# Channel-major projections packed two channel blocks per PSUM bank, with PSUM results consumed directly by the elementwise steps (conv branch, gates, merge, MLP up)

A Trainium2 kernel in Tile, reviewed for correctness before it was run.

## The reference

~~~python
import math
import jax, jax.numpy as jnp
from jax import lax
import numpy as np
D_MODEL = 2048
BATCH = 1
SEQ = 256
DEPTH = 1
GRID_W = 64
HEAD_DIM = 128
N_Q_HEADS = 16
N_KV_HEADS = 4
GROUP = N_Q_HEADS // N_KV_HEADS
ATTN_WIDTH = N_Q_HEADS * HEAD_DIM
KV_WIDTH = N_KV_HEADS * HEAD_DIM
CONV_WIDTH = D_MODEL
CONV_K = 3
D_FF = 4 * D_MODEL
Q_BLOCK = 128
ROPE_THETA = 10000.0
RMS_EPS = 1e-6
AXIS_DIM = HEAD_DIM // 2
N_FREQ = AXIS_DIM // 2
IN_SPLITS = (CONV_WIDTH, CONV_WIDTH, CONV_WIDTH, ATTN_WIDTH, KV_WIDTH, KV_WIDTH, D_MODEL, D_MODEL)
IN_WIDTH = sum(IN_SPLITS)
IN_OFFSETS = tuple(int(o) for o in np.cumsum(IN_SPLITS)[:-1])
kernel_name = 'hybrid_shortconv_gqa_axial_encoder'
def rmsnorm(x, g):
    xf = x.astype(jnp.float32)
    y = xf * lax.rsqrt(jnp.mean(xf * xf, axis=-1, keepdims=True) + RMS_EPS)
    return (y * g.astype(jnp.float32)).astype(x.dtype)
def axial_rope_tables(seq_len):
    rows = seq_len // GRID_W
    row_idx = jnp.repeat(jnp.arange(rows, dtype=jnp.int32), GRID_W)
    col_idx = jnp.tile(jnp.arange(GRID_W, dtype=jnp.int32), rows)
    inv_freq = ROPE_THETA ** (-jnp.arange(0, AXIS_DIM, 2, dtype=jnp.float32) / AXIS_DIM)
    ang = jnp.stack([row_idx.astype(jnp.float32)[:, None] * inv_freq,
                     col_idx.astype(jnp.float32)[:, None] * inv_freq], axis=1)
    return jnp.cos(ang), jnp.sin(ang)
def apply_axial_rope(x, cos, sin):
    b, s, h, _ = x.shape
    xr = x.astype(jnp.float32).reshape(b, s, h, 2, 2, N_FREQ)
    x1, x2 = xr[..., 0, :], xr[..., 1, :]
    c, sn = cos[None, :, None], sin[None, :, None]
    out = jnp.stack([x1 * c - x2 * sn, x2 * c + x1 * sn], axis=-2)
    return out.reshape(b, s, h, HEAD_DIM).astype(x.dtype)
def short_conv_mixer(conv_b, conv_c, h_in, w_conv, w_out):
    u = conv_c * h_in
    up = jnp.pad(u, ((0, 0), (1, 1), (0, 0)))
    conv = w_conv[0] * up[:, :-2] + w_conv[1] * up[:, 1:-1] + w_conv[2] * up[:, 2:]
    return (conv_b * conv) @ w_out
def block_gqa(q, k, v):
    b, s, _, _ = q.shape
    nb = s // Q_BLOCK
    scale = 1.0 / math.sqrt(HEAD_DIM)
    qb = (q * scale).reshape(b, nb, Q_BLOCK, N_KV_HEADS, GROUP, HEAD_DIM).transpose(1, 0, 2, 3, 4, 5)
    def one_block(q_blk):
        scores = jnp.einsum('bqkgd,bskd->bkgqs', q_blk, k).astype(jnp.float32)
        p = jax.nn.softmax(scores, axis=-1).astype(v.dtype)
        return jnp.einsum('bkgqs,bskd->bqkgd', p, v)
    o = lax.map(one_block, qb)
    return o.transpose(1, 0, 2, 3, 4, 5).reshape(b, s, ATTN_WIDTH)
def setup_inputs(seed: int = 0) -> dict:
    key = jax.random.key(seed)
    ks = jax.random.split(key, 16)
    f32 = jnp.float32
    nrm = lambda k, shape, scale: jax.random.normal(k, shape, f32) * scale
    gain = lambda k, shape: 1.0 + 0.02 * jax.random.normal(k, shape, f32)
    return {
        'x': jax.random.normal(ks[0], (BATCH, SEQ, D_MODEL), f32),
        'norm_mix_pre': gain(ks[1], (DEPTH, D_MODEL)),
        'w_in': nrm(ks[2], (DEPTH, D_MODEL, IN_WIDTH), D_MODEL ** -0.5),
        'gate_bias': nrm(ks[3], (DEPTH, 2 * D_MODEL), 0.01),
        'conv_w': nrm(ks[4], (DEPTH, CONV_K, CONV_WIDTH), CONV_K ** -0.5),
        'q_norm': gain(ks[5], (DEPTH, HEAD_DIM)),
        'k_norm': gain(ks[6], (DEPTH, HEAD_DIM)),
        'w_out_conv': nrm(ks[7], (DEPTH, CONV_WIDTH, D_MODEL), CONV_WIDTH ** -0.5),
        'w_out_attn': nrm(ks[8], (DEPTH, ATTN_WIDTH, D_MODEL), ATTN_WIDTH ** -0.5),
        'w_merge': nrm(ks[9], (DEPTH, D_MODEL, D_MODEL), D_MODEL ** -0.5),
        'norm_mix_post': gain(ks[10], (DEPTH, D_MODEL)),
        'norm_mlp_pre': gain(ks[11], (DEPTH, D_MODEL)),
        'w_up': nrm(ks[12], (DEPTH, D_MODEL, D_FF), D_MODEL ** -0.5),
        'w_down': nrm(ks[13], (DEPTH, D_FF, D_MODEL), D_FF ** -0.5),
        'norm_mlp_post': gain(ks[14], (DEPTH, D_MODEL)),
    }
def reference(x, norm_mix_pre, w_in, gate_bias, conv_w, q_norm, k_norm, w_out_conv, w_out_attn,
              w_merge, norm_mix_post, norm_mlp_pre, w_up, w_down, norm_mlp_post):
    b, s, _ = x.shape
    cos, sin = axial_rope_tables(s)
    for l in range(DEPTH):
        h = rmsnorm(x, norm_mix_pre[l])
        z = h @ w_in[l]
        conv_b, conv_c, conv_in, q, k, v, g_a, g_b = jnp.split(z, IN_OFFSETS, axis=-1)
        y_a = short_conv_mixer(conv_b, conv_c, conv_in, conv_w[l], w_out_conv[l])
        q = apply_axial_rope(rmsnorm(q.reshape(b, s, N_Q_HEADS, HEAD_DIM), q_norm[l]), cos, sin)
        k = apply_axial_rope(rmsnorm(k.reshape(b, s, N_KV_HEADS, HEAD_DIM), k_norm[l]), cos, sin)
        v = v.reshape(b, s, N_KV_HEADS, HEAD_DIM)
        y_b = block_gqa(q, k, v) @ w_out_attn[l]
        gates = jax.nn.sigmoid(jnp.concatenate([g_a, g_b], axis=-1) + gate_bias[l])
        gate_a, gate_b = jnp.split(gates, 2, axis=-1)
        mixed = (gate_a * y_a + gate_b * y_b) @ w_merge[l]
        x = x + rmsnorm(mixed, norm_mix_post[l])
        h = rmsnorm(x, norm_mlp_pre[l])
        f = jnp.square(jax.nn.relu(h @ w_up[l])) @ w_down[l]
        x = x + rmsnorm(f, norm_mlp_post[l])
    return x
_drawn_inputs = setup_inputs
def setup_inputs(seed=0):
    import zlib
    import numpy as np
    out = dict(_drawn_inputs(seed))
    spreads = {}
    factors = {'gate_bias': 8.0,
     'q_norm': 8.0,
     'k_norm': 8.0,
     'norm_mix_post': 10.395,
     'norm_mlp_pre': 41.999,
     'norm_mlp_post': 56.286}
    for name, (base, spread) in spreads.items():
        noise = np.random.default_rng([zlib.crc32(name.encode()), seed]).standard_normal(out[name].shape)
        drawn = base * np.exp(spread * noise) if base else spread * noise
        out[name] = __import__('jax').numpy.asarray(drawn.astype(out[name].dtype))
    for name, factor in factors.items():
        out[name] = (out[name] * factor).astype(out[name].dtype)
    return out
~~~

## The kernel before

This version passed the check below.

~~~python
import math
from contextlib import ExitStack
import concourse.bass as bass
import concourse.tile as tile
from concourse import mybir
from concourse.masks import make_identity
from concourse._compat import with_exitstack
F32 = mybir.dt.float32
F32R = mybir.dt.float32r
AF = mybir.ActivationFunctionType
ALU = mybir.AluOpType
AX = mybir.AxisListType
P = 128
D = 2048
T = 256
NT = T // P
KT = D // P
CH = 512
HD = 128
NKV = 4
GRP = 4
DFF = 4 * D
EPS = 1e-6
C_CB, C_CC, C_CH, C_Q, C_K, C_V, C_GA, C_GB = 0, 4, 8, 12, 16, 17, 18, 22
@with_exitstack
def trunk_kernel(
    ctx: ExitStack,
    tc: tile.TileContext,
    x: bass.AP,
    xT: bass.AP,
    chan: bass.AP,
    rows: bass.AP,
    heads: bass.AP,
    rope: bass.AP,
    w_in: bass.AP,
    w_oc: bass.AP,
    w_oa: bass.AP,
    w_mg: bass.AP,
    w_up: bass.AP,
    w_dn: bass.AP,
    out: bass.AP,
):
    nc = tc.nc
    KG = 2
    KA = 2
    KD = 2
    RB = 8 // KD
    WB = 8 // KG
    CCB = 3
    END = 2
    LAG = 8 // KG
    WARM = 9
    const = ctx.enter_context(tc.tile_pool(name="const", bufs=1))
    big = ctx.enter_context(tc.tile_pool(name="big", bufs=1))
    wts = ctx.enter_context(tc.tile_pool(name="wts", bufs=WB))
    wk = ctx.enter_context(tc.tile_pool(name="wk", bufs=2))
    sm = ctx.enter_context(tc.tile_pool(name="sm", bufs=2))
    ps_acc = ctx.enter_context(tc.tile_pool(name="ps_acc", bufs=4, space=bass.MemoryType.PSUM))
    ps_tr = ctx.enter_context(tc.tile_pool(name="ps_tr", bufs=2, space=bass.MemoryType.PSUM))
    ps_at = ctx.enter_context(tc.tile_pool(name="ps_at", bufs=2, space=bass.MemoryType.PSUM))
    mixing = ExitStack()
    mx = mixing.enter_context(tc.tile_pool(name="mx", bufs=2))
    def split(src, hi, lo, scale=None):
        if scale is None:
            nc.scalar.copy(hi, src)
            nc.vector.tensor_tensor(lo, src, hi.bitcast(F32), op=ALU.subtract)
        else:
            nc.scalar.activation(hi, src, AF.Copy, scale=scale)
            nc.vector.scalar_tensor_tensor(
                lo, src, scale, hi.bitcast(F32), op0=ALU.mult, op1=ALU.subtract
            )
    def pair(tag):
        both = big.tile([P, 2, KT, T], F32R, tag=tag, name=tag)
        return both[:, 0], both[:, 1], both
    todo = []
    clock = [0]
    count = [0]
    rings = [wts]
    turn = [0]
    def later(delay, fn):
        todo.append((clock[0] + 2 * delay, fn))
    def tick(n=1):
        clock[0] += n * KG
        while True:
            due = [e for e in todo if e[0] <= clock[0]]
            if not due:
                return
            for e in due:
                todo.remove(e)
            for e in due:
                e[1]()
    def flush():
        while todo:
            tick()
    def weights(wv, k0, k1, ahead=None):
        for kd in range(k0, k1, KD):
            raw = wts.tile([P, KD, CH], F32, name="raw", bufs=RB)
            step = KD if not ahead else 1 if kd == k0 else KA
            for kg in range(0, KD, step):
                if ahead:
                    ahead(kd + kg, step)
                nc.sync.dma_start(raw[:, kg : kg + step, :], wv[:, kd + kg : kd + kg + step, :])
            for kg in range(0, KD, KG):
                pool = rings[count[0] // WB % len(rings)]
                count[0] += 1
                hi = pool.tile([P, KG, CH], F32R, name="whi")
                lo = pool.tile([P, KG, CH], F32R, name="wlo")
                parts = KG if ahead and kd == k0 else 1
                for g in range(parts):
                    gs = slice(g * KG // parts, (g + 1) * KG // parts)
                    split(raw[:, kg + gs.start : kg + gs.stop, :], hi[:, gs, :], lo[:, gs, :])
                yield kd + kg, hi, lo
    def linear(act, wv, done, k0=0, k1=KT, lag=0, ahead=None):
        ah, al, _ = act
        accs = [ps_acc.tile([P, CH], F32, name="acc") for _ in range(NT)]
        def step(t, k, wh, wl):
            ts_ = slice(t * P, (t + 1) * P)
            for g in range(KG):
                a = k - k0 + g
                first, last = a == 0, a == k1 - k0 - 1
                nc.tensor.matmul(accs[t], lhsT=ah[:, a, ts_], rhs=wh[:, g, :], start=first, stop=False)
                nc.tensor.matmul(accs[t], lhsT=ah[:, a, ts_], rhs=wl[:, g, :], start=False, stop=False)
                nc.tensor.matmul(accs[t], lhsT=al[:, a, ts_], rhs=wh[:, g, :], start=False, stop=last)
            if k + KG == k1:
                done(t, accs[t])
        behind = []
        for gran in weights(wv, k0, k1, ahead):
            behind.append(gran)
            step(0, *gran)
            if len(behind) > lag:
                step(1, *behind.pop(0))
            tick()
        for gran in behind:
            step(1, *gran)
    def linear_channels(act, wv, done):
        both = act[2]
        if len(rings) > 1:
            turn[0] += 1
        pools = ((ps_tr, "tr"), (ps_at, "at")) * 2 if turn[0] % 2 else ((ps_acc, "acc"),) * 4
        accs = [pool.tile([P, 2, T], F32, name=name) for pool, name in pools]
        def step(c, k, wh, wl):
            cs = slice(c * P, (c + 1) * P)
            for g in range(KG):
                a = k + g
                nc.tensor.matmul(accs[c], lhsT=wh[:, g, cs], rhs=both[:, :, a, :], start=a == 0, stop=False)
                nc.tensor.matmul(
                    accs[c][:, 0, :], lhsT=wl[:, g, cs], rhs=both[:, 0, a, :], start=False, stop=a == KT - 1
                )
        end = []
        for gran in weights(wv, 0, KT):
            if gran[0] >= KT - END * KG:
                end.append(gran)
            else:
                for c in range(CH // P):
                    step(c, *gran)
                tick()
        for c in range(CH // P):
            for gran in end:
                step(c, *gran)
            done(c, accs[c])
            if c % 2:
                tick(END // 2)
    def joined(dst, acc):
        with tc.high_priority():
            nc.scalar.copy(dst, acc[:, 1, :])
            nc.vector.tensor_tensor(dst, acc[:, 0, :], dst, op=ALU.add)
    def along_rows(dst, cols):
        rb = ps_at.tile([P, T], F32, name="at")
        ones = wk.tile([P, P], F32, tag="cc", bufs=CCB, name="ones")
        nc.vector.memset(ones, 1.0)
        for t in range(NT):
            diag = wk.tile([P, P], F32, tag="cc", bufs=CCB, name="diag")
            nc.vector.tensor_scalar_mul(diag, ident, cols[t])
            nc.tensor.matmul(rb[:, t * P : (t + 1) * P], lhsT=ones, rhs=diag, start=True, stop=True)
        nc.vector.tensor_copy(dst, rb)
    def bank(n):
        return (ps_tr, "tr") if len(rings) == 1 or n % 2 == 0 else (ps_at, "at")
    def to_channels(src, sink, delay=2):
        def part(c):
            pool, name = bank(c // 2)
            tr = pool.tile([P, 2, T], F32, name=name)
            for i in range(2):
                for t in range(NT):
                    nc.tensor.transpose(
                        tr[:, i, t * P : (t + 1) * P], src[t][:, (c + i) * P : (c + i + 1) * P], ident
                    )
            sink(c, tr)
        for c in range(0, CH // P, 2):
            later(delay + c // 2, lambda c=c: part(c))
    def rsqrt_mean(dst, ss, n):
        ms = sm.tile(list(ss.shape), F32, name="ms")
        nc.vector.tensor_scalar(ms, ss, 1.0 / n, EPS, op0=ALU.mult, op1=ALU.add)
        nc.gpsimd.tensor_tensor(dst, ms, mhalf.broadcast_to(list(ss.shape)), op=ALU.pow)
    def row_squares(dst, src):
        junk = wk.tile([P, CH], F32, tag="cc", bufs=CCB, name="junk")
        nc.scalar.activation(junk, src, AF.Square, accum_out=dst)
    def total(dst, parts):
        s = sm.tile([P, NT], F32, name="tot")
        nc.vector.tensor_reduce(s, parts, axis=AX.X, op=ALU.add)
        rsqrt_mean(dst, s, D)
    zero = mx.tile([P, P], F32, tag="pp", name="zero", bufs=3)
    nc.vector.memset(zero, 0.0)
    with tc.high_priority():
        warm = ps_tr.tile([P, P], F32, name="tr")
        for _ in range(WARM):
            nc.tensor.matmul(warm, lhsT=zero, rhs=zero, start=True, stop=True)
        act = sm.tile([P, 1], F32, name="act")
        nc.scalar.activation(act, zero[:, :1], AF.Square)
    ident = const.tile([P, P], F32, name="ident")
    make_identity(nc, ident)
    mhalf = const.tile([P, 1], F32, name="mhalf")
    nc.vector.memset(mhalf, -0.5)
    ch = const.tile([P, 7, KT], F32, name="ch")
    nc.scalar.dma_start(ch, chan)
    g_pre, g_mlp, cw = ch[:, 0, :], ch[:, 1, :], ch[:, 2:5, :]
    g_bias = ch[:, 5:7, :]
    hT = pair("A")
    def first_operands(k, n):
        xt = mx.tile([P, KA, T], F32, tag="rope", bufs=4, name="xt")
        nc.sync.dma_start(xt[:, :n, :], xT[:, k : k + n, :])
        for i in range(n):
            split(xt[:, i, :], hT[0][:, k + i, :], hT[1][:, k + i, :], scale=g_pre[:, k + i : k + i + 1])
    rstd = const.tile([P, NT], F32, name="rstd")
    norm_row = wk.tile([P, 2, T], F32, name="bias", bufs=1)
    xv = x.rearrange("(t p) d -> p t d", p=P)
    tabs = [mx.tile([P, 2, NT, HD], F32, name=f"tab{i}", bufs=1) for i in range(2)]
    def norm_in():
        ss0 = const.tile([P, NT, 4], F32, name="ss0")
        for j in range(4):
            xj = mx.tile([P, NT, CH], F32, tag="t4", bufs=4, name="xj")
            nc.sync.dma_start(xj, xv[:, :, j * CH : (j + 1) * CH])
            for t in range(NT):
                row_squares(ss0[:, t, j : j + 1], xj[:, t, :])
        total(rstd, ss0)
        along_rows(norm_row[:, 0, :], [rstd[:, t : t + 1] for t in range(NT)])
        nc.vector.tensor_tensor(norm_row[:, 1, :], norm_row[:, 0, :], norm_row[:, 0, :], op=ALU.mult)
    def tables():
        rp = mx.tile([P, 2, NT, HD], F32, tag="pr", bufs=2, name="rp")
        nc.sync.dma_start(rp, rope)
        hg = mx.tile([P, 2, HD], F32, tag="pr", bufs=2, name="hg")
        nc.sync.dma_start(hg, heads.partition_broadcast(P))
        for i, tab in enumerate(tabs):
            for t in range(NT):
                g4 = hg[:, i, :].rearrange("p (a h f) -> p a h f", a=2, h=2)
                nc.vector.tensor_tensor(tab[:, 0, t, :], rp[:, 0, t, :], hg[:, i, :], op=ALU.mult)
                s4 = tab[:, 1, t, :].rearrange("p (a h f) -> p a h f", a=2, h=2)
                r4 = rp[:, 1, t, :].rearrange("p (a h f) -> p a h f", a=2, h=2)
                for h in range(2):
                    nc.vector.tensor_tensor(s4[:, :, h, :], r4[:, :, h, :], g4[:, :, 1 - h, :], op=ALU.mult)
            if i == 0:
                nc.vector.tensor_scalar_mul(tab, tab, 1.0 / math.sqrt(HD))
    def head_norm_rope(w, tab, hi, lo, delay, wait=0, **kw):
        rot = []
        def done(t, acc):
            if wait:
                later(wait + 2 * t, lambda: rotate(t, acc))
            else:
                rotate(t, acc)
        def rotate(t, acc):
            z = mx.tile([P, CH], F32, tag="rope", name="z", bufs=4)
            nc.scalar.activation(z, acc, AF.Copy, scale=rstd[:, t : t + 1])
            sq = mx.tile([P, 4, HD], F32, tag="rope", name="sq", bufs=4)
            nc.vector.tensor_tensor(sq.rearrange("p h f -> p (h f)"), z, z, op=ALU.mult)
            ss = sm.tile([P, 4], F32, name="ss")
            nc.vector.tensor_reduce(ss, sq, axis=AX.X, op=ALU.add)
            rs = sm.tile([P, 4], F32, name="rs")
            rsqrt_mean(rs, ss, HD)
            a = mx.tile([P, CH], F32, tag="rope", name="ra", bufs=4)
            b = sq.rearrange("p h f -> p (h f)")
            nc.vector.tensor_tensor(
                a.rearrange("p (h f) -> p h f", h=4),
                z.rearrange("p (h f) -> p h f", h=4),
                tab[:, 0, t, :].unsqueeze(1).broadcast_to([P, 4, HD]),
                op=ALU.mult,
            )
            z5 = z.rearrange("p (h a r f) -> p h a r f", h=4, a=2, r=2)
            b5 = b.rearrange("p (h a r f) -> p h a r f", h=4, a=2, r=2)
            s5 = tab[:, 1, t, :].rearrange("p (a r f) -> p a r f", a=2, r=2)
            for r in range(2):
                nc.vector.tensor_tensor(
                    b5[:, :, :, r, :],
                    z5[:, :, :, 1 - r, :],
                    s5[:, :, r, :].unsqueeze(1).broadcast_to([P, 4, 2, HD // 4]),
                    op=ALU.mult,
                )
            nc.vector.tensor_tensor(a, a, b, op=ALU.add)
            nc.vector.tensor_tensor(
                a.rearrange("p (h f) -> p h f", h=4),
                a.rearrange("p (h f) -> p h f", h=4),
                rs.unsqueeze(2).broadcast_to([P, 4, HD]),
                op=ALU.mult,
            )
            rot.append(a)
            if t == NT - 1:
                to_channels(rot, lambda c, tr: split(tr, hi[:, c : c + 2, :], lo[:, c : c + 2, :]), delay)
        linear(hT, w, done, **kw)
    kv = big.tile([P, 4, NKV, T], F32R, tag="M", name="kv")
    kh = kv[:, 0]
    kl = kv[:, 1]
    later(9, tables)
    later(11, norm_in)
    head_norm_rope(w_in[C_K], tabs[1], kh, kl, 7, wait=6, ahead=first_operands)
    vh = kv[:, 2].rearrange("p a b -> p (a b)").rearrange("p (t c) -> p t c", t=NT)
    vl = kv[:, 3].rearrange("p a b -> p (a b)").rearrange("p (t c) -> p t c", t=NT)
    linear(
        hT, w_in[C_V], lambda t, acc: split(acc, vh[:, t, :], vl[:, t, :], scale=rstd[:, t : t + 1])
    )
    oT = pair("C")
    yT = pair("B")
    def mm3(acc, a, b, first, last):
        nc.tensor.matmul(acc, lhsT=a[0], rhs=b[0], start=first, stop=False)
        nc.tensor.matmul(acc, lhsT=a[0], rhs=b[1], start=False, stop=False)
        nc.tensor.matmul(acc, lhsT=a[1], rhs=b[0], start=False, stop=last)
    def attention(j):
        qh = mx.tile([P, GRP, T], F32R, tag="t4", bufs=4, name="qh")
        ql = mx.tile([P, GRP, T], F32R, tag="t4", bufs=4, name="ql")
        head_norm_rope(w_in[C_Q + j], tabs[0], qh, ql, 6)
        hs = slice(j * HD, (j + 1) * HD)
        def scores(hp, t, prob):
            ts_ = slice(t * P, (t + 1) * P)
            sc = ps_at.tile([P, 2, T], F32, name="at")
            for i in range(2):
                mm3(sc[:, i, :], (qh[:, hp + i, ts_], ql[:, hp + i, ts_]), (kh[:, j, :], kl[:, j, :]), True, True)
            nmax = sm.tile([P, 2], F32, name="nmax")
            nc.vector.tensor_reduce(nmax, sc, axis=AX.X, op=ALU.max, negate=True)
            pr = mx.tile([P, 2, T], F32, name="pr")
            den = sm.tile([P, 2], F32, name="den")
            for i in range(2):
                nc.scalar.activation(
                    pr[:, i, :], sc[:, i, :], AF.Exp, bias=nmax[:, i : i + 1], accum_out=den[:, i : i + 1]
                )
            rden = sm.tile([P, 2], F32, name="rden")
            nc.vector.reciprocal(rden, den)
            for i in range(2):
                nc.vector.tensor_scalar_mul(pr[:, i, :], pr[:, i, :], rden[:, i : i + 1])
            prob.append(pr)
        def turn(i, prob, pT):
            tr = ps_tr.tile([P, NT, T], F32, name="tr")
            for s in range(NT):
                for t in range(NT):
                    nc.tensor.transpose(tr[:, s, t * P : (t + 1) * P], prob[t][:, i, s * P : (s + 1) * P], ident)
            ph = mx.tile([P, NT, T], F32R, tag="pp", name="ph", bufs=3)
            pl = mx.tile([P, NT, T], F32R, tag="pp", name="pl", bufs=3)
            split(tr, ph, pl)
            pT.append((ph, pl))
        def values(i, pT, ovs):
            if i == 0:
                ovs.append(ps_at.tile([P, 2, T], F32, name="at"))
            ph, pl = pT[i]
            for s in range(NT):
                mm3(ovs[0][:, i, :], (vh[:, s, hs], vl[:, s, hs]), (ph[:, s, :], pl[:, s, :]), s == 0, s == NT - 1)
        def heads_out(hp, ovs):
            h0 = j * GRP + hp
            split(ovs[0], oT[0][:, h0 : h0 + 2, :], oT[1][:, h0 : h0 + 2, :])
        at = 9
        for hp in range(0, GRP, 2):
            prob, pT, ovs = [], [], []
            for t in range(NT):
                later(at + t, lambda hp=hp, t=t, prob=prob: scores(hp, t, prob))
            for i in range(2):
                later(at + 3 + i, lambda i=i, prob=prob, pT=pT: turn(i, prob, pT))
                later(at + 4 + i, lambda i=i, pT=pT, ovs=ovs: values(i, pT, ovs))
            later(at + 5, lambda hp=hp, ovs=ovs: heads_out(hp, ovs))
            at += 5
    def conv(j):
        up = mx.tile([P, 4, T], F32, tag="t4", bufs=4, name="up")
        cv = mx.tile([P, 4, T], F32, tag="t4", bufs=4, name="cv")
        bs = []
        def product(c):
            i2 = slice(c, c + 2)
            nc.vector.tensor_tensor(up[:, i2, :], up[:, i2, :], cv[:, i2, :], op=ALU.mult)
            nc.vector.tensor_tensor(
                up[:, i2, :], up[:, i2, :], norm_row[:, 1, :].unsqueeze(1).broadcast_to([P, 2, T]), op=ALU.mult
            )
        def shifts(i):
            d = j * 4 + i
            nc.vector.tensor_scalar_mul(cv[:, i, :], up[:, i, :], cw[:, 1, d : d + 1])
            for s, to, of in ((0, slice(1, T), slice(0, T - 1)), (2, slice(0, T - 1), slice(1, T))):
                nc.vector.scalar_tensor_tensor(
                    cv[:, i, to], up[:, i, of], cw[:, s, d : d + 1], cv[:, i, to], op0=ALU.mult, op1=ALU.add
                )
            nc.vector.tensor_tensor(cv[:, i, :], cv[:, i, :], norm_row[:, 0, :], op=ALU.mult)
        def inner(c, acc):
            joined(cv[:, c, :], acc)
            if c % 2:
                later(1 + c // 2, lambda: product(c - 1))
                for i in (c - 1, c):
                    later(3 + 2 * i, lambda i=i: shifts(i))
        def outer(c, acc):
            if c % 2 == 0:
                bs.append(wk.tile([P, 2, T], F32, tag="cc", bufs=CCB, name="cc"))
            b = bs[-1]
            joined(b[:, c % 2, :], acc)
            if c % 2:
                later(2 + c // 2, lambda: gated(b, c - 1))
        def gated(b, c):
            nc.vector.tensor_tensor(b, b, cv[:, c : c + 2, :], op=ALU.mult)
            d = j * 4 + c
            split(b, yT[0][:, d : d + 2, :], yT[1][:, d : d + 2, :])
        linear_channels(hT, w_in[C_CC + j], lambda c, acc: joined(up[:, c, :], acc))
        linear_channels(hT, w_in[C_CH + j], inner)
        linear_channels(hT, w_in[C_CB + j], outer)
    for j in range(4):
        attention(j)
        conv(j)
    flush()
    mixing.close()
    wts2 = ctx.enter_context(tc.tile_pool(name="wts2", bufs=WB))
    late = ctx.enter_context(tc.tile_pool(name="late", bufs=1))
    rings.append(wts2)
    def gate(col, j, which):
        g = late.tile([P, 4, T], F32, name="gate")
        def done(c, acc):
            joined(g[:, c, :], acc)
            if c % 2:
                i2 = slice(c - 1, c + 1)
                nc.vector.tensor_tensor(
                    g[:, i2, :], g[:, i2, :], norm_row[:, 0, :].unsqueeze(1).broadcast_to([P, 2, T]), op=ALU.mult
                )
                for i in range(c - 1, c + 1):
                    d = j * 4 + i
                    nc.scalar.activation(g[:, i, :], g[:, i, :], AF.Sigmoid, bias=g_bias[:, which, d : d + 1])
        linear_channels(hT, w_in[col + j], done)
        return g
    m = big.tile([P, KT, T], F32, tag="M", name="m")
    for j in range(4):
        g = gate(C_GA, j, 0)
        def done(c, acc):
            mc = m[:, j * 4 + c, :]
            joined(mc, acc)
            if c % 2:
                m2 = m[:, j * 4 + c - 1 : j * 4 + c + 1, :]
                nc.vector.tensor_tensor(m2, m2, g[:, c - 1 : c + 1, :], op=ALU.mult)
        linear_channels(yT, w_oc[j], done)
    mT = pair("B")
    for j in range(4):
        g = gate(C_GB, j, 1)
        ys = []
        def done(c, acc):
            if c % 2 == 0:
                ys.append(wk.tile([P, 2, T], F32, tag="cc", bufs=CCB, name="cc"))
            y = ys[-1]
            joined(y[:, c % 2, :], acc)
            if c % 2:
                d = j * 4 + c - 1
                nc.vector.tensor_tensor(y, y, g[:, c - 1 : c + 1, :], op=ALU.mult)
                nc.vector.tensor_tensor(y, y, m[:, d : d + 2, :], op=ALU.add)
                split(y, mT[0][:, d : d + 2, :], mT[1][:, d : d + 2, :])
        linear_channels(oT, w_oa[j], done)
    def gain_row(r):
        g = wk.tile([P, CH], F32, name="bias", bufs=1)
        nc.scalar.dma_start(g, rows[r : r + 1, :].partition_broadcast(P))
        return g
    rows1 = const.tile([P, 6], F32, name="rows1")
    def row_rsqrt(parts, t, at):
        s = sm.tile([P, 1], F32, name="s1")
        nc.vector.tensor_reduce(s, parts[:, t, :], axis=AX.X, op=ALU.add)
        r = rows1[:, at : at + 1]
        rsqrt_mean(r, s, D)
        return r
    ss1 = const.tile([P, NT, 4], F32, name="ss1")
    ss2 = const.tile([P, NT, 4], F32, name="ss2")
    xr = big.tile([P, 2, NT, D], F32, tag="A", name="xr")[:, 0]
    nc.scalar.dma_start(xr, xv)
    x2T = pair("C")
    rstd2 = [None] * NT
    mgs = []
    def merged(j):
        g = gain_row(j)
        def done(t, acc):
            if not mgs:
                mgs.append(big.tile([P, NT, D], F32, tag="M", name="mg"))
            mg = mgs[0]
            row_squares(ss1[:, t, j : j + 1], acc)
            nc.vector.tensor_tensor(mg[:, t, j * CH : (j + 1) * CH], acc, g, op=ALU.mult)
            if j == 3:
                residual(t, mg)
        linear(mT, w_mg[j], done, lag=LAG if j == 3 else 0)
    def residual(t, x2):
        r = row_rsqrt(ss1, t, t)
        ts_ = slice(t * P, (t + 1) * P)
        for c in range(4):
            cs = slice(c * CH, (c + 1) * CH)
            nc.vector.scalar_tensor_tensor(x2[:, t, cs], x2[:, t, cs], r, xr[:, t, cs], op0=ALU.mult, op1=ALU.add)
            pool, name = bank(c)
            tr = pool.tile([P, 4, P], F32, name=name)
            for i in range(4):
                d = c * 4 + i
                nc.tensor.transpose(tr[:, i, :], x2[:, t, d * P : (d + 1) * P], ident)
            ds = slice(c * 4, c * 4 + 4)
            n = wk.tile([P, 4, P], F32, tag="cc", bufs=CCB, name="cc")
            nc.vector.tensor_tensor(n, tr, g_mlp[:, ds].unsqueeze(2).broadcast_to([P, 4, P]), op=ALU.mult)
            split(n, x2T[0][:, ds, ts_], x2T[1][:, ds, ts_])
    for j in range(4):
        merged(j)
    x2 = mgs[0]
    rstd2_row = late.tile([P, T], F32, name="rstd2_row")
    def norms():
        for t in range(NT):
            for j in range(4):
                row_squares(ss2[:, t, j : j + 1], x2[:, t, j * CH : (j + 1) * CH])
            rstd2[t] = row_rsqrt(ss2, t, 2 + t)
        along_rows(rstd2_row, rstd2)
    later(6, norms)
    facc = big.tile([P, 2, NT, D], F32, tag="B", name="facc")[:, 0]
    ss3 = const.tile([P, NT, 4], F32, name="ss3")
    outv = out.rearrange("(t p) d -> p t d", p=P)
    def hidden_channels(q, j, fT):
        fs = []
        def done(c, acc):
            if c % 2 == 0:
                fs.append(wk.tile([P, 2, T], F32, tag="cc", bufs=CCB, name="cc"))
            f = fs[-1]
            joined(f[:, c % 2, :], acc)
            if c % 2:
                nc.vector.tensor_tensor(f, f, rstd2_row.unsqueeze(1).broadcast_to([P, 2, T]), op=ALU.mult)
                nc.vector.scalar_tensor_tensor(f, f, 0.0, f, op0=ALU.max, op1=ALU.mult)
                d = j * 4 + c - 1
                split(f, fT[0][:, d : d + 2, :], fT[1][:, d : d + 2, :])
        linear_channels(x2T, w_up[q * 4 + j], done)
    def hidden(q, j, fT):
        fs = []
        def done(t, acc):
            f = wk.tile([P, CH], F32, tag="cc", bufs=CCB, name="cc")
            nc.scalar.activation(f, acc, AF.Relu, scale=rstd2[t])
            nc.vector.tensor_tensor(f, f, f, op=ALU.mult)
            fs.append(f)
        def sink(c, tr):
            d = j * 4 + c
            split(tr, fT[0][:, d : d + 2, :], fT[1][:, d : d + 2, :])
        linear(x2T, w_up[q * 4 + j], done, lag=LAG if q == 0 and j == 0 else 0)
        to_channels(fs, sink)
    before = [None] * NT
    def finish(t, last):
        ms = sm.tile([P, 1], F32, name="ms3")
        nc.vector.scalar_tensor_tensor(ms, ss3[:, t, 3:4], 1.0 / D, before[t], op0=ALU.mult, op1=ALU.add)
        r = sm.tile([P, 1], F32, name="rs3")
        nc.gpsimd.tensor_tensor(r, ms, mhalf, op=ALU.pow)
        for c in range(4):
            js = slice(c * CH, (c + 1) * CH)
            f = facc[:, t, js] if c < 3 else last
            nc.vector.scalar_tensor_tensor(x2[:, t, js], f, r, x2[:, t, js], op0=ALU.mult, op1=ALU.add)
            nc.sync.dma_start(outv[:, t, js], x2[:, t, js])
    def down(q, j, fT):
        js = slice(j * CH, (j + 1) * CH)
        g = gain_row(4 + j) if q == 3 else None
        def done(t, acc):
            fj = facc[:, t, js]
            if q == 0:
                nc.scalar.copy(fj, acc)
                return
            nc.vector.tensor_tensor(fj, acc, fj, op=ALU.add)
            if q < 3:
                return
            row_squares(ss3[:, t, j : j + 1], fj)
            if j < 3:
                nc.vector.tensor_tensor(fj, fj, g, op=ALU.mult)
            else:
                last = wk.tile([P, CH], F32, tag="cc", bufs=CCB, name="cc")
                nc.vector.tensor_tensor(last, fj, g, op=ALU.mult)
                finish(t, last)
            if j == 2:
                s = sm.tile([P, 1], F32, name="s1")
                nc.vector.tensor_reduce(s, ss3[:, t, :3], axis=AX.X, op=ALU.add)
                before[t] = rows1[:, 4 + t : 5 + t]
                nc.vector.tensor_scalar(before[t], s, 1.0 / D, EPS, op0=ALU.mult, op1=ALU.add)
        linear(fT, w_dn[j], done, q * KT, (q + 1) * KT, lag=LAG if q == 3 and j == 3 else 0)
    for q in range(4):
        fT = pair("A")
        for j in range(4):
            if q == 0 and j == 0:
                hidden(q, j, fT)
            else:
                hidden_channels(q, j, fT)
        for j in range(4):
            down(q, j, fT)
def _tiles(w):
    import numpy as np
    k, n = w.shape
    return np.ascontiguousarray(w.reshape(k // P, P, n // CH, CH).transpose(2, 1, 0, 3))
def _rope():
    import numpy as np
    pos = np.arange(T)
    inv = np.float32(10000.0) ** (-np.arange(0, 64, 2, dtype=np.float32) / np.float32(64))
    ang = np.stack([(pos // 64).astype(np.float32)[:, None] * inv, (pos % 64).astype(np.float32)[:, None] * inv], 1)
    c, s = np.cos(ang), np.sin(ang)
    c = np.stack([c, c], 2).reshape(NT, P, HD)
    s = np.stack([-s, s], 2).reshape(NT, P, HD)
    return np.ascontiguousarray(np.stack([c, s]).transpose(2, 0, 1, 3)).astype(np.float32)
def kernel(**inputs):
    import numpy as np
    import concourse.bacc as bacc
    from concourse.bass_utils import run_bass_kernel_spmd
    v = {k: np.asarray(a) for k, a in inputs.items()}
    col = lambda a: a.reshape(KT, P).T
    x = v["x"][0]
    cw = v["conv_w"][0]
    data = {
        "x": np.ascontiguousarray(x),
        "xT": np.ascontiguousarray(x.T.reshape(KT, P, T).transpose(1, 0, 2)),
        "chan": np.ascontiguousarray(
            np.stack(
                [col(a) for a in (v["norm_mix_pre"][0], v["norm_mlp_pre"][0], *cw, *v["gate_bias"][0].reshape(2, D))], 1
            )
        ),
        "rows": np.concatenate([v["norm_mix_post"][0], v["norm_mlp_post"][0]]).reshape(8, CH),
        "heads": np.stack([v["q_norm"][0], v["k_norm"][0]]),
        "rope": _rope(),
        "w_in": _tiles(v["w_in"][0]),
        "w_oc": _tiles(v["w_out_conv"][0]),
        "w_oa": _tiles(v["w_out_attn"][0]),
        "w_mg": _tiles(v["w_merge"][0]),
        "w_up": _tiles(v["w_up"][0]),
        "w_dn": _tiles(v["w_down"][0]),
    }
    nc = bacc.Bacc("TRN2", target_bir_lowering=False, num_devices=1)
    arrays, args = {}, []
    for name, a in data.items():
        arrays[f"in_{name}"] = a
        args.append(nc.dram_tensor(f"in_{name}", a.shape, mybir.dt.from_np(a.dtype), kind="ExternalInput").ap())
    args.append(nc.dram_tensor("out_0", (T, D), F32, kind="ExternalOutput").ap())
    with tile.TileContext(nc) as tc:
        trunk_kernel(tc, *args)
    r = run_bass_kernel_spmd(nc, [arrays], core_ids=[0])
    return r.results[0]["out_0"].reshape(1, T, D)
~~~

## The change

The change halves the PSUM used by `linear_channels`: two 128-channel blocks share one 2 KiB accumulator bank, and the hi/lo product is three accumulating matmuls per block instead of a wide pass whose two halves had to be summed afterwards. With complete sums in PSUM, the `joined` copy-and-add disappears. Each consumer (short conv, gates, output projections, squared-ReLU MLP) takes a finished pair of blocks straight from the bank in its first elementwise instruction. Two accumulators per call also let successive projections alternate over the four `ps_acc` banks.

~~~diff
--- before.py
+++ after.py
@@ -75,9 +75,8 @@
     todo = []
     clock = [0]
     count = [0]
     rings = [wts]
-    turn = [0]
     def later(delay, fn):
         todo.append((clock[0] + 2 * delay, fn))
     def tick(n=1):
         clock[0] += n * KG
@@ -132,20 +131,24 @@
             tick()
         for gran in behind:
             step(1, *gran)
     def linear_channels(act, wv, done):
-        both = act[2]
-        if len(rings) > 1:
-            turn[0] += 1
-        pools = ((ps_tr, "tr"), (ps_at, "at")) * 2 if turn[0] % 2 else ((ps_acc, "acc"),) * 4
-        accs = [pool.tile([P, 2, T], F32, name=name) for pool, name in pools]
+        ah, al, _ = act
+        accs = [ps_acc.tile([P, 2, T], F32, name="acc") for _ in range(CH // P // 2)]
         def step(c, k, wh, wl):
             cs = slice(c * P, (c + 1) * P)
+            acc = accs[c // 2][:, c % 2, :]
             for g in range(KG):
                 a = k + g
-                nc.tensor.matmul(accs[c], lhsT=wh[:, g, cs], rhs=both[:, :, a, :], start=a == 0, stop=False)
                 nc.tensor.matmul(
-                    accs[c][:, 0, :], lhsT=wl[:, g, cs], rhs=both[:, 0, a, :], start=False, stop=a == KT - 1
+                    acc, lhsT=wh[:, g, cs], rhs=ah[:, a, :], start=a == 0 and c % 2 == 0, stop=False,
+                    skip_group_check=True,
+                )
+                nc.tensor.matmul(
+                    acc, lhsT=wh[:, g, cs], rhs=al[:, a, :], start=False, stop=False, skip_group_check=True
+                )
+                nc.tensor.matmul(
+                    acc, lhsT=wl[:, g, cs], rhs=ah[:, a, :], start=False, stop=a == KT - 1, skip_group_check=True
                 )
         end = []
         for gran in weights(wv, 0, KT):
             if gran[0] >= KT - END * KG:
@@ -153,18 +156,14 @@
             else:
                 for c in range(CH // P):
                     step(c, *gran)
                 tick()
-        for c in range(CH // P):
+        for c in range(0, CH // P, 2):
             for gran in end:
                 step(c, *gran)
-            done(c, accs[c])
-            if c % 2:
-                tick(END // 2)
-    def joined(dst, acc):
-        with tc.high_priority():
-            nc.scalar.copy(dst, acc[:, 1, :])
-            nc.vector.tensor_tensor(dst, acc[:, 0, :], dst, op=ALU.add)
+                step(c + 1, *gran)
+            done(c, accs[c // 2])
+            tick(END // 2)
     def along_rows(dst, cols):
         rb = ps_at.tile([P, T], F32, name="at")
         ones = wk.tile([P, P], F32, tag="cc", bufs=CCB, name="ones")
         nc.vector.memset(ones, 1.0)
@@ -364,12 +363,16 @@
             at += 5
     def conv(j):
         up = mx.tile([P, 4, T], F32, tag="t4", bufs=4, name="up")
         cv = mx.tile([P, 4, T], F32, tag="t4", bufs=4, name="cv")
-        bs = []
-        def product(c):
+        def product(c, acc):
             i2 = slice(c, c + 2)
-            nc.vector.tensor_tensor(up[:, i2, :], up[:, i2, :], cv[:, i2, :], op=ALU.mult)
+            with tc.high_priority():
+                nc.vector.tensor_tensor(up[:, i2, :], acc, up[:, i2, :], op=ALU.mult)
+            later(1 + c // 2, lambda: scaled(i2))
+            for i in (c, c + 1):
+                later(3 + 2 * i, lambda i=i: shifts(i))
+        def scaled(i2):
             nc.vector.tensor_tensor(
                 up[:, i2, :], up[:, i2, :], norm_row[:, 1, :].unsqueeze(1).broadcast_to([P, 2, T]), op=ALU.mult
             )
         def shifts(i):
@@ -379,27 +382,19 @@
                 nc.vector.scalar_tensor_tensor(
                     cv[:, i, to], up[:, i, of], cw[:, s, d : d + 1], cv[:, i, to], op0=ALU.mult, op1=ALU.add
                 )
             nc.vector.tensor_tensor(cv[:, i, :], cv[:, i, :], norm_row[:, 0, :], op=ALU.mult)
-        def inner(c, acc):
-            joined(cv[:, c, :], acc)
-            if c % 2:
-                later(1 + c // 2, lambda: product(c - 1))
-                for i in (c - 1, c):
-                    later(3 + 2 * i, lambda i=i: shifts(i))
+        def first(c, acc):
+            with tc.high_priority():
+                nc.scalar.copy(up[:, c : c + 2, :], acc)
         def outer(c, acc):
-            if c % 2 == 0:
-                bs.append(wk.tile([P, 2, T], F32, tag="cc", bufs=CCB, name="cc"))
-            b = bs[-1]
-            joined(b[:, c % 2, :], acc)
-            if c % 2:
-                later(2 + c // 2, lambda: gated(b, c - 1))
-        def gated(b, c):
-            nc.vector.tensor_tensor(b, b, cv[:, c : c + 2, :], op=ALU.mult)
+            b = wk.tile([P, 2, T], F32, tag="cc", bufs=CCB, name="cc")
+            with tc.high_priority():
+                nc.vector.tensor_tensor(b, acc, cv[:, c : c + 2, :], op=ALU.mult)
             d = j * 4 + c
-            split(b, yT[0][:, d : d + 2, :], yT[1][:, d : d + 2, :])
-        linear_channels(hT, w_in[C_CC + j], lambda c, acc: joined(up[:, c, :], acc))
-        linear_channels(hT, w_in[C_CH + j], inner)
+            later(2 + c // 2, lambda: split(b, yT[0][:, d : d + 2, :], yT[1][:, d : d + 2, :]))
+        linear_channels(hT, w_in[C_CC + j], first)
+        linear_channels(hT, w_in[C_CH + j], product)
         linear_channels(hT, w_in[C_CB + j], outer)
     for j in range(4):
         attention(j)
         conv(j)
@@ -410,43 +405,35 @@
     rings.append(wts2)
     def gate(col, j, which):
         g = late.tile([P, 4, T], F32, name="gate")
         def done(c, acc):
-            joined(g[:, c, :], acc)
-            if c % 2:
-                i2 = slice(c - 1, c + 1)
+            i2 = slice(c, c + 2)
+            with tc.high_priority():
                 nc.vector.tensor_tensor(
-                    g[:, i2, :], g[:, i2, :], norm_row[:, 0, :].unsqueeze(1).broadcast_to([P, 2, T]), op=ALU.mult
+                    g[:, i2, :], acc, norm_row[:, 0, :].unsqueeze(1).broadcast_to([P, 2, T]), op=ALU.mult
                 )
-                for i in range(c - 1, c + 1):
-                    d = j * 4 + i
-                    nc.scalar.activation(g[:, i, :], g[:, i, :], AF.Sigmoid, bias=g_bias[:, which, d : d + 1])
+            for i in range(c, c + 2):
+                d = j * 4 + i
+                nc.scalar.activation(g[:, i, :], g[:, i, :], AF.Sigmoid, bias=g_bias[:, which, d : d + 1])
         linear_channels(hT, w_in[col + j], done)
         return g
     m = big.tile([P, KT, T], F32, tag="M", name="m")
     for j in range(4):
         g = gate(C_GA, j, 0)
         def done(c, acc):
-            mc = m[:, j * 4 + c, :]
-            joined(mc, acc)
-            if c % 2:
-                m2 = m[:, j * 4 + c - 1 : j * 4 + c + 1, :]
-                nc.vector.tensor_tensor(m2, m2, g[:, c - 1 : c + 1, :], op=ALU.mult)
+            with tc.high_priority():
+                nc.vector.tensor_tensor(m[:, j * 4 + c : j * 4 + c + 2, :], acc, g[:, c : c + 2, :], op=ALU.mult)
         linear_channels(yT, w_oc[j], done)
     mT = pair("B")
     for j in range(4):
         g = gate(C_GB, j, 1)
-        ys = []
         def done(c, acc):
-            if c % 2 == 0:
-                ys.append(wk.tile([P, 2, T], F32, tag="cc", bufs=CCB, name="cc"))
-            y = ys[-1]
-            joined(y[:, c % 2, :], acc)
-            if c % 2:
-                d = j * 4 + c - 1
-                nc.vector.tensor_tensor(y, y, g[:, c - 1 : c + 1, :], op=ALU.mult)
-                nc.vector.tensor_tensor(y, y, m[:, d : d + 2, :], op=ALU.add)
-                split(y, mT[0][:, d : d + 2, :], mT[1][:, d : d + 2, :])
+            y = wk.tile([P, 2, T], F32, tag="cc", bufs=CCB, name="cc")
+            with tc.high_priority():
+                nc.vector.tensor_tensor(y, acc, g[:, c : c + 2, :], op=ALU.mult)
+            d = j * 4 + c
+            nc.vector.tensor_tensor(y, y, m[:, d : d + 2, :], op=ALU.add)
+            split(y, mT[0][:, d : d + 2, :], mT[1][:, d : d + 2, :])
         linear_channels(oT, w_oa[j], done)
     def gain_row(r):
         g = wk.tile([P, CH], F32, name="bias", bufs=1)
         nc.scalar.dma_start(g, rows[r : r + 1, :].partition_broadcast(P))
@@ -505,19 +492,15 @@
     facc = big.tile([P, 2, NT, D], F32, tag="B", name="facc")[:, 0]
     ss3 = const.tile([P, NT, 4], F32, name="ss3")
     outv = out.rearrange("(t p) d -> p t d", p=P)
     def hidden_channels(q, j, fT):
-        fs = []
         def done(c, acc):
-            if c % 2 == 0:
-                fs.append(wk.tile([P, 2, T], F32, tag="cc", bufs=CCB, name="cc"))
-            f = fs[-1]
-            joined(f[:, c % 2, :], acc)
-            if c % 2:
-                nc.vector.tensor_tensor(f, f, rstd2_row.unsqueeze(1).broadcast_to([P, 2, T]), op=ALU.mult)
-                nc.vector.scalar_tensor_tensor(f, f, 0.0, f, op0=ALU.max, op1=ALU.mult)
-                d = j * 4 + c - 1
-                split(f, fT[0][:, d : d + 2, :], fT[1][:, d : d + 2, :])
+            f = wk.tile([P, 2, T], F32, tag="cc", bufs=CCB, name="cc")
+            with tc.high_priority():
+                nc.vector.tensor_tensor(f, acc, rstd2_row.unsqueeze(1).broadcast_to([P, 2, T]), op=ALU.mult)
+            nc.vector.scalar_tensor_tensor(f, f, 0.0, f, op0=ALU.max, op1=ALU.mult)
+            d = j * 4 + c
+            split(f, fT[0][:, d : d + 2, :], fT[1][:, d : d + 2, :])
         linear_channels(x2T, w_up[q * 4 + j], done)
     def hidden(q, j, fT):
         fs = []
         def done(t, acc):
~~~

## The check

The check is the build for the chip, then a run in the instruction-level simulator with its race detector on. The run must end, and the outputs must be finite and agree with the reference within bounds. The ways it can end:

A. it passes
B. a data race: two accesses to the same memory (SBUF, PSUM or DRAM) that nothing orders, a PSUM bank conflict among them
C. a semaphore race: a wait that different increments can meet, or an increment or clear that is not ordered with a wait and can change what the wait sees
D. deadlock or hang: instructions wait on each other for ever, whether the build finds the cycle, the simulator stops, or the run times out
E. NaN or inf turns up in an output or on the way
F. wrong values: finite, but they differ from the reference by more than the check allows
G. a read of memory that was never written or still holds another tile's data, or an access out of bounds
H. the build refuses the kernel: no space, an operand or instruction that the hardware rules do not allow, or a check of the builder such as low-precision accumulation
I. the chip stops the program with an error

## The review, before the run

**PSUM groups in a shared bank.** `start=a == 0 and c % 2 == 0` starts the bank only on the even block. The Trainium skill's PSUM page says a starting matmul clears the written bits of the whole 2 KiB bank on the quadrants it writes. The odd block's first matmul (`start=False`) therefore finds its columns 256–511 clear and overwrites.
- The even block is issued first, and both blocks write the same bank of one tile, so nothing lets the odd one overtake it.
- The second and third products accumulate. `skip_group_check=True` covers the interleaved groups.
- All 16 values of `a` reach each half: six granules in the loop, then k=12 and k=14 from `end`. Safe.

**PSUM slots.** Each call takes two `acc` tiles of four; `linear` also takes two. The total is 4+2+2 = 8 banks. Each pair is read only after both halves are finished. Safe.

**Operand rules.** Every new vector instruction has one PSUM input and one SBUF input. Shapes are [P, 2, T] on both sides. No call to `joined` and no use of the old `turn` list remains. Safe.

**Closures.** `b`, `d` and `i2` are locals of each call, and `i=i` is bound. Safe.

**`wk` tag "cc".** Two `b` tiles live at once against three slots, as before. No cycle found.

**`m`, `mT`, gates, `hidden_channels`.** Their SBUF operands are written earlier in program order. Safe.

**The conv branch's `cv` tile deserves the least trust.** Formerly `joined(cv[:, c, :], acc)` wrote `cv` in the CH projection, and `gated` read it through `later(2 + c // 2, ...)`. Now only `shifts` writes `cv`, and `outer` reads `cv[:, c : c + 2, :]` at once. Program order must place both shifts first, because Tile orders a read only after writes already traced.

Count in ticks; one tick adds `KG` = 2, and `later` adds 2 per unit of delay. Let X be the tick at which CH calls `product(0, ...)`.

| Tick | Event |
|---|---|
| X | `product(0)`: shifts(0) due X+3, shifts(1) due X+5 |
| X+1 | `product(2)`: shifts(2) due X+1+7 = X+8, shifts(3) due X+1+9 = X+10 |
| X+2 | CH ends, CB starts |
| X+8 | sixth CB granule ticks and runs shifts(2); then `outer(0)` |
| X+9 | `outer(2)` reads `cv[:, 2:4, :]` |
| X+10 | shifts(3) makes the first write of `cv[:, 3, :]` |

`outer(0)` is covered. `outer(2)` is traced one tick before `shifts(3)`. The old `gated` for that pair ran at X+9+3 = X+12, which hid the late shift. Moving the multiply into `outer` removed that margin and kept only `split` behind the delay.

At `outer(2)` the tile already has a slot, from `shifts(0)`, but block 3 has no writer in this tile. The `t4` tag has four slots, and the four `xj` tiles of `norm_in` filled them earlier. Block 3 therefore most likely still holds bytes of an earlier `t4` tile, and the simulator refuses such a read. If the slot had never been written, the bytes would be NaN, which is the same fault. The later `shifts(3)` is only a write after a read, which Tile orders, so no race is reported. This already occurs at `j = 0` and repeats for each `j`.

**Deadlock.** `cv` is first written later than before, but still after `up` and before the next `qh`. The order of first writes over `t4` is unchanged, and every predecessor's last access is traced earlier. None found.

**Numerics.** The same three hi/lo products are kept, now all summed in PSUM. Harmless.

Chances: A 4%, B 2%, C 1%, D 2%, E 6%, F 4%, G 78%, H 3%, I 0%.

Forecast: G

## The result

The version read memory that it had not written, or went out of bounds.

~~~text
RuntimeError: Attempt to read data for sbuf tensor cv_747 (id: 147) accessed memory that's potentially conflicting with
  - xj_402 (line 229, id: 71)
~~~

## The repair

A later version passed the same check. Against the failing version:

~~~diff
--- before.py
+++ after.py
@@ -370,7 +370,7 @@
                 nc.vector.tensor_tensor(up[:, i2, :], acc, up[:, i2, :], op=ALU.mult)
             later(1 + c // 2, lambda: scaled(i2))
             for i in (c, c + 1):
-                later(3 + 2 * i, lambda i=i: shifts(i))
+                later(2 + 2 * (i % 2), lambda i=i: shifts(i))
         def scaled(i2):
             nc.vector.tensor_tensor(
                 up[:, i2, :], up[:, i2, :], norm_row[:, 1, :].unsqueeze(1).broadcast_to([P, 2, T]), op=ALU.mult
~~~

## Why

**The fault.** In `conv`, the new `outer` reads `cv` at once: `nc.vector.tensor_tensor(b, acc, cv[:, c : c + 2, :], op=ALU.mult)`. The only writer of `cv` left is `shifts`, and it is postponed by `later(3 + 2 * i, lambda i=i: shifts(i))`. For block 3 the postponed write is traced after the read.

**The arithmetic.** `tick` adds `KG` = 2 to the clock, and `later` adds 2 per unit of delay, so one unit is one tick. Each `linear_channels` call has eight granules: six tick in the loop and two wait in `end`. After them come `done(0, ...)`, one tick, `done(2, ...)`, one tick.

Let X be the tick of the CH projection's `product(0, ...)`.

- At X, `shifts(0)` is set for X+3 and `shifts(1)` for X+5.
- At X+1, `product(2, ...)` sets `shifts(2)` for X+1+7 = X+8 and `shifts(3)` for X+1+9 = X+10.
- CH ends at X+2. The six loop ticks of CB reach X+8, where `shifts(2)` runs, and then `outer(0, ...)` runs. Its blocks 0 and 1 are written.
- After one more tick, `outer(2, ...)` runs at X+9 and reads `cv[:, 2:4, :]`. Block 2 is written, block 3 is not.
- The tick to X+10 runs `shifts(3)`, the first write of block 3.

By itself Tile orders a read only behind writes already traced, and the kernel adds no edge by hand, so nothing holds `outer(2, ...)` back for block 3.

**The message.** `cv` is on tag `t4` with `bufs=4`, as are the four `xj` tiles of `norm_in`. A `cv` and an `xj` are both 4 KiB per partition. After the four `xj`, the next `t4` tiles in code order are `qh`, `ql`, `up` and `cv` of `j = 0`. `cv_747` gained a slot with its first `shifts`, and bytes that it had not written still belonged to `xj_402`. That fits the read in `j = 0`, the first in code order that reaches an unwritten block.

**Why the version before passed.** There `joined(cv[:, c, :], acc)` wrote every block of `cv` in CH. The multiply sat in `gated`, which for the second pair ran at X+9+3 = X+12, after `shifts(3)` at X+10. The change removed both the early write and the delay of the multiply.

**The repair.** Its one changed line is `later(2 + 2 * (i % 2), lambda i=i: shifts(i))`. `shifts(0)` and `shifts(1)` now run at X+2 and X+4, `shifts(2)` at X+1+2 = X+3 and `shifts(3)` at X+1+4 = X+5. All four are traced before `outer(0, ...)` at X+8.

The earlier shifts still see scaled input. For the first pair `scaled` runs at X+1. For the second it falls due at X+3, together with `shifts(2)`; it is appended to `todo` first, and `tick` calls due entries in list order.

This cures the fault: the product is now formed from finished convolution values. The diff has no unrelated lines.

**Not settled.** The message names neither the reading instruction nor the block; both come from the count above. The failing run stopped there, so the same reads in trips `j = 1` to `j = 3` were not seen to fail, though the tick arithmetic is the same for each.

## On a chip

By the code it would do harm: block 3 of `cv` would be multiplied in before its convolution is written, so that block of `yT` would be built from leftover bytes, with `shifts(3)` overwriting them too late. No chip run is shown, and no skill page is needed for the argument.

## The review in hindsight

The review was right in both cause and letter. The deciding step was to note that `shifts` had become the only writer of `cv`, and then to put `product`, `shifts` and `outer` on one tick axis instead of trusting that a whole projection lies between them. That gave `outer(2)` at X+9 against `shifts(3)` at X+10, a miss of one tick.

Comparing with the old `gated` at X+12 showed where the margin had gone. The slot history of `t4` named the `xj` tiles as the likely holder, and the tool's message then reported one of them. The count also kept it from blaming `outer(0)`, whose two blocks are written in time.

No real flaw touches the forecast. Its statement that the fault repeats for each `j` follows from the arithmetic but was not seen in the run.

## What to carry to other kernels

When a kernel postpones work through its own clock, the order in which callbacks are traced is the program order, and Tile by itself, without an edge added by hand, orders a read only behind writes already traced. If a change moves a consumer out of a delayed callback, count the tick of every producer it reads, down to the last block, against the consumer's new tick. Check also whether a removed early write was what made the whole tile written. A repair that shortens delays must be counted the same way against the steps that feed the moved work, ties on one tick included.
